# A change to a kernel

A Trainium2 kernel in raw Bass. Each change is traced through the code before it is run; then its result is given, and at the end why.

## The inputs

From the reference program:

~~~python
D_MODEL = 1024
BATCH = 1
SEQ = 256
DEPTH = 2
DEC_BATCH = 8
DEC_SEQ = 8
PAST_LEN = 2048
PAGE_SIZE = 128
N_PAIRS = DEPTH // 2
D_A = D_MODEL // 2
CONV_A = 31
D_INNER = D_MODEL
SSM_HEADDIM = 64
SSM_HEADS = D_INNER // SSM_HEADDIM
SSM_GROUPS = 2
SSM_STATE = 128
SSM_CONV = 4
CONV_DIM = D_INNER + 2 * SSM_GROUPS * SSM_STATE
SSD_CHUNK = 128
HEAD_DIM = 64
N_HEADS = (D_MODEL // 2) // HEAD_DIM
N_KV = 2
ROT_DIM = HEAD_DIM // 4
ROPE_THETA = 500000.0
IDX_HEADS = 4
IDX_DIM = 64
TOPK_MAX = 256
Q_BLOCK = 128
D_D = D_MODEL // 2
CONV_D = 3
D_FF = 2816
N_EXPERTS = 8
TOP_K = 2
EPS = 1e-6
NEG = -1e30
E_SPLIT = [D_A, D_A, D_INNER, CONV_DIM, SSM_HEADS]
O_SPLIT = [N_HEADS * HEAD_DIM, N_KV * HEAD_DIM, N_KV * HEAD_DIM, IDX_HEADS * IDX_DIM, IDX_DIM, IDX_HEADS, D_D, D_D, D_D]
E_IN = sum(E_SPLIT)
O_IN = sum(O_SPLIT)
E_MIX = D_A + D_INNER
O_MIX = N_HEADS * HEAD_DIM + D_D
kernel_name = 'hybrid_conformer_ssd_dsa_decoder_step'
F32 = jnp.float32
~~~

The reference program's inputs, by name, type and shape:

~~~text
x_prompt: float32 [1, 256, 1024]
x_sample: float32 [8, 8, 1024]
state_conv_a: float32 [1, 8, 30, 512]
state_ssm: float32 [1, 8, 16, 64, 128]
state_conv_b: float32 [1, 8, 3, 1536]
cache_k: float32 [1, 160, 128, 2, 64]
cache_v: float32 [1, 160, 128, 2, 64]
cache_kidx: float32 [1, 160, 128, 64]
state_conv_d: float32 [1, 8, 2, 512]
page_table: int32 [8, 16]
e_norm_mix: float32 [1, 1024]
e_w_in: float32 [1, 1024, 3600]
e_conv_a_w: float32 [1, 31, 512]
e_conv_a_b: float32 [1, 512]
e_ln_a_g: float32 [1, 512]
e_ln_a_b: float32 [1, 512]
e_conv_b_w: float32 [1, 4, 1536]
e_conv_b_b: float32 [1, 1536]
e_dt_bias: float32 [1, 16]
e_a_log: float32 [1, 16]
e_d_skip: float32 [1, 16]
e_ssm_norm: float32 [1, 1024]
e_w_out: float32 [1, 1536, 1024]
e_norm_ffn: float32 [1, 1024]
e_w_gate: float32 [1, 1024, 2816]
e_w_up: float32 [1, 1024, 2816]
e_w_down: float32 [1, 2816, 1024]
o_norm_mix: float32 [1, 1024]
o_w_in: float32 [1, 1024, 2628]
o_q_norm: float32 [1, 64]
o_k_norm: float32 [1, 64]
o_kidx_g: float32 [1, 64]
o_kidx_b: float32 [1, 64]
o_conv_d_w: float32 [1, 3, 512]
o_w_out: float32 [1, 1024, 1024]
o_norm_ffn: float32 [1, 1024]
o_w_router: float32 [1, 1024, 8]
o_b_router: float32 [1, 8]
o_we_gate: float32 [1, 8, 1024, 2816]
o_we_up: float32 [1, 8, 1024, 2816]
o_we_down: float32 [1, 8, 2816, 1024]
~~~

## The kernel

This version passes the check below. Parts that the changes do not touch are left out, as marked.

~~~python
from contextlib import ExitStack
import concourse.bass as bass
from concourse import mybir
from concourse.alu_op_type import AluOpType as ALU
F32 = mybir.dt.float32
I32 = mybir.dt.int32
U32 = mybir.dt.uint32
ACT = mybir.ActivationFunctionType
AX = mybir.AxisListType.X
ds = bass.ds
P = 128
D = 1024
KD = D // P
SEQ = 256
NB = 8
NT = 8
NS = NB * NT
T = SEQ + NS
TILES = [(0, 0, P), (1, P, P), (2, 2 * P, NS)]
DA = 512
CA = DA // P
WA = 31
XC = 12
WB = 4
NH = 16
HP = 64
NG = 2
NST = 128
DFF = 2816
FS = 256
NSTEP = DFF // FS
NE = 8
PAST = 2048
PAGE = 128
N_POOL = 160
NPG = PAST // PAGE
KEYS = PAST + NT
TOPP = 64
TOPS = 256
EPS = 1e-6
NEG = -1e30
TAKEN = -3e38
CAP = 128
NOVER = 2 * T // CAP - 1
NQ = 8
HD = 64
E_IN = 2 * DA + D + XC * P + NH
O_IN = 512 + 128 + 128 + 256 + 64 + 4 + 3 * DA
CONST = {}
_at = 0
for _n, _w in (("ident", 128), ("ones", 128), ("tri_p", 128), ("tri_s", 64), ("last_s", 64), ("mask_p", 128),
               ("mask_s", 64), ("causal", 512), ("new_ok", 8), ("new_neg", 8), ("cos", 24), ("sin", 24),
               ("batch", 8), ("slots", 128), ("half", 3), ("head_row", 16 * 128)):
    CONST[_n] = (_at, _w)
    _at += _w
NCONST = _at
def constants():
    import numpy as np
    c = np.zeros((P, NCONST), np.float32)
    def put(name, a):
        o, w = CONST[name]
        a = np.asarray(a, np.float32).reshape(a.shape[0], -1)
        c[:a.shape[0], o:o + a.shape[1]] = a
    i = np.arange(P)
    j = np.arange(NS)
    put("ident", np.eye(P))
    put("ones", np.ones((P, P)))
    put("tri_p", i[:, None] <= i[None, :])
# ... lines 69 to 91 left out
RING = 0
SLOT = 4096
STEP = 8 * FS * 2 + 2 * D
NSLOT = 4
TAIL = RING + 4 * SLOT
FIXED = RING + NSLOT * STEP
class Own:
    def __init__(self, eng, semaphore):
        self.eng, self.semaphore, self.n = eng, semaphore, 0
    def mark(self, ins):
        ins.then_inc(self.semaphore, 1)
        self.n += 1
    def wait(self, behind=0):
        if self.n > behind:
            self.eng.wait_ge(self.semaphore, self.n - behind)
    def link(self, ins):
        self.mark(ins)
        self.wait()
def step_program(nc, inp, out):
    with ExitStack() as ctx:
        arena = ctx.enter_context(nc.sbuf_tensor("arena", [P, 53000], F32))
        psum = ctx.enter_context(nc.psum_tensor("psum", [P, 8 * 512], F32))
        sems = {}
        def sem(name):
            if name not in sems:
                sems[name] = ctx.enter_context(nc.semaphore(name))
            return sems[name]
        where = [FIXED]
        def at(off, *dims):
            n = 1
            for d in dims:
                n *= d
            v = arena[:, off:off + n]
            if len(dims) == 2:
                v = v.rearrange("p (a b) -> p a b", a=dims[0])
            elif len(dims) == 3:
                v = v.rearrange("p (a b c) -> p a b c", a=dims[0], b=dims[1])
            elif len(dims) == 4:
                v = v.rearrange("p (a b c d) -> p a b c d", a=dims[0], b=dims[1], c=dims[2])
            return v
        def new(*dims):
            n = 1
            for d in dims:
                n *= d
            v = at(where[0], *dims)
            where[0] += n
            assert where[0] <= 53000, where[0]
            return v
        def bank(i, *dims):
            v = psum[:, 512 * i:512 * i + 512]
            if dims:
                n = 1
                for d in dims:
                    n *= d
                v = psum[:, 512 * i:512 * i + n]
                if len(dims) == 2:
                    v = v.rearrange("p (a b) -> p a b", a=dims[0])
                elif len(dims) == 3:
                    v = v.rearrange("p (a b c) -> p a b c", a=dims[0], b=dims[1])
            return v
        const = new(NCONST)
        K = {n: const[:, o:o + w] for n, (o, w) in CONST.items()}
        ident = K["ident"]
        ones = K["ones"]
        causal = K["causal"].rearrange("p (a b) -> p a b", a=2)
# ... lines 157 to 159 left out
        HEAD_ROW = FIXED + CONST["head_row"][0]
        x = new(3, D)
        HT = where[0]
# ... lines 163 to 176 left out
        FREE = where[0]
# ... lines 178 to 181 left out
        XBC = where[0]
        xbc_p = new(XC, WB - 1 + SEQ)
        xbc_s = new(XC, NB, WB - 1 + NT)
        Z = where[0]
        z = new(3, D)
        XT = where[0]
# ... lines 188 to 192 left out
        TMP = TAIL + XC * T + 3 * NG * NST
# ... lines 194 to 221 left out
        def slot(s):
            o = RING + s * STEP
            return at(o, KD, FS), at(o + KD * FS, KD, FS), at(o + 2 * KD * FS, 2, D)
# ... lines 225 to 231 left out
        WORK = where[0]
# ... lines 233 to 244 left out
        ZB = where[0]
# ... lines 246 to 253 left out
        tail_dp, tail_ds = at(ZB + 3 * 1092 + 3 * 4 * P, DA), at(ZB + 3 * 1092 + 3 * 4 * P + DA, DA)
        squares1 = at(ZB + 3 * 1092, 3, 640)
        din_t = at(ZB + 3 * 1092, CA, T)
        where[0] = ZB
        relu_s = [new(KEYS) for _ in range(2)]
        relu_p = at(ZB, 4, SEQ)
        sc_p = at(ZB + 4 * SEQ, 2, SEQ)
        kidx = [at(RING + 3 * 4096 + 1024 * i, NPG, HD) for i in range(2)]
        kidxT = [at(RING + 3 * 4096 + 2048 + 1024 * i, NPG // 2, P) for i in range(2)]
        B3 = ZB
        probs = at(B3, KEYS)
        k_pages = [at(B3 + KEYS, NPG, P), at(HEAD_ROW, NPG, P)]
        k_T = at(RING + 4 * SLOT, PAST)
        v_pages = [at(RING + 3 * 4096 + 2048 * i, NPG, P) for i in range(2)]
        probsT = at(HT, 17, P)
        probs_p = at(B3, 8, SEQ)
        probs_pT = at(HT, 8, 2, P)
        sel = at(FREE, 3, NE, CAP)
        moe_silu = at(FREE + 3 * NE * CAP, 2, CAP)
        moe_ff = at(FREE + 3 * NE * CAP + 2 * CAP, 4, CAP)
        MH = FREE + 3 * NE * CAP + 6 * CAP
        moe_h = at(MH, NE, KD, CAP)
        moe_y = at(MH, NE, D)
        xn3 = at(MH + NE * D, 3, D)
        selT = at(HT, NE, T)
        where[0] = MH + NE * D + 3 * D
        logits, routed, gate, rank = new(3, NE), new(3, NE), new(3, NE), new(3, NE)
        top, first, second = new(3, 8), new(3, NE), new(3, NE)
        top_i = new(3, 8).bitcast(U32)
        top_f = new(3, 8)
        counts, more, before = new(NE), [new(NE), new(NE)], new(NE)
        upto = [new(16), new(16)]
        over_e, over_at, over_rank = new(NOVER + 1), new(NOVER), new(3, 1)
        over_i = new(NOVER + 1).bitcast(I32)
        gap, e_gap, g_one, g_two = new(3), new(3), new(3), new(3)
        pieces1 = [(5, 512, 512), (0, 1024, 68), (1, 0, 512), (2, 1092, 512), (3, 2116, 512), (4, 1604, 512)]
        def piece1(p):
            return at(RING + p * SLOT, KD, 512)
        RSTD = [1, 6, 7, 10]
        ONCE = {
            "vector": ["dt_abs_ready", "dA_ready", "ua_centred", "ua_normed", "c_pad_ready", "dA_rows_ready",
                       "tok_cleared", "ki_centred", "din_free", "cd_last_ready", "conv_d_ready", "q_packed",
                       "sc_p_taken", "work_s_ready", "rep_ready", "bias_s_ready", "routed_ready", "gap_ready", "over_ready"
                       ],
            "scalar": ["dt_log_ready", "squares_ready", "decs_ready", "qk_squared", "ki_squared", "ws_ready",
                       "e_gap_ready"],
            "tensor": ["paramsT_mm", "dt_mm", "tails_mm", "mean_mm", "var_mm", "inter_mm", "dA_sum_mm", "stateT1_mm",
                       "wsT_mm", "isum_mm", "logits_mm", "rank_mm"],
        }
        done = {engine: 0 for engine in ONCE}
        def reached(name):
            for engine, names in ONCE.items():
                if name in names:
                    return sem(engine + "_reached"), names.index(name) + 1
        def reaches(name):
            for engine, names in ONCE.items():
                if name in names:
                    assert names[done[engine]] == name, name
                    done[engine] += 1
                    return sem(engine + "_reached"), 1
        def while_overflow(eng, body):
            eng.wait_ge(*reached("over_ready"))
            n = eng.value_load(over_i[0:1, NOVER:NOVER + 1], min_val=0, max_val=NOVER)
            with eng.Fori(0, NOVER) as w:
                with eng.If(w < n):
                    body(w)
# ... lines 320 to 326 left out
        def piece(n):
            return at(RING + (n % 4) * SLOT, 8, 512)
        @block.sync
        def _(sp):
# ... lines 331 to 342 left out
            def ff_step(names, e, j):
                g, u, dn = slot(j % NSLOT)
                for dst, name, rows_ in ((g, names[0], False), (u, names[1], False), (dn, names[2], True)):
                    w = inp[name][0] if e is None else inp[name][0, e]
                    if e is not None and not isinstance(e, int):
                        w = inp[name][0, ds(e, 1)]
                        src = (w[:, j * FS:(j + 1) * FS, :].rearrange("e (k p) n -> p (e k) n", p=P) if rows_ else
                               w[:, :, j * FS:(j + 1) * FS].rearrange("e (k p) n -> p (e k) n", p=P))
                    else:
                        src = (w[j * FS:(j + 1) * FS, :].rearrange("(k p) n -> p k n", p=P) if rows_ else
                               w[:, j * FS:(j + 1) * FS].rearrange("(k p) n -> p k n", p=P))
                    sp.dma_start(dst, src).then_inc(sem(f"weights{j % NSLOT}"), 16)
# ... lines 355 to 365 left out
            for b in range(NB):
                if b >= 2:
                    sp.wait_ge(sem("kidxT_mm"), 2 * (b - 1))
                with sp.Fori(0, NPG) as j:
                    page = sp.value_load(pages.bitcast(I32)[0:1, ds(j + b * NPG, 1)], min_val=0, max_val=N_POOL - 1)
                    sp.dma_start(kidx[b % 2][:, ds(j, 1), :], inp["cache_kidx"][0, ds(page, 1)].rearrange("a p d -> p a d")
                                 ).then_inc(sem(f"kidx{b % 2}"), 16)
            def w_out1(h, p):
                w = inp["o_w_out"][0, :, 512 * h:512 * h + 512]
                dst = piece1(p)
                for g in range(2):
                    sp.dma_start(dst[64 * g:64 * g + 64, 0:4, :],
                                 w[256 * g:256 * g + 256, :].rearrange("(r d) n -> d r n", d=HD)).then_inc(sem(f"out{h}"), 16)
                sp.dma_start(dst[:, 4:8, :], w[512:, :].rearrange("(k p) n -> p k n", p=P)).then_inc(sem(f"out{h}"), 16)
# ... lines 380 to 387 left out
            for b in range(NB):
# ... lines 389 to 391 left out
                with sp.Fori(0, NPG) as j:
                    page = sp.value_load(pages.bitcast(I32)[0:1, ds(j + b * NPG, 1)], min_val=0, max_val=N_POOL - 1)
                    sp.dma_start(k_pages[b % 2][:, ds(j, 1), :],
                                 inp["cache_k"][0, ds(page, 1)].rearrange("a p g d -> p a (g d)")
                                 ).then_inc(sem(f"kidx{b % 2}"), 16)
                    sp.dma_start(v_pages[b % 2][:, ds(j, 1), :],
                                 inp["cache_v"][0, ds(page, 1)].rearrange("a p g d -> p a (g d)")
                                 ).then_inc(sem(f"v_in{b % 2}"), 16)
            sp.wait_ge(sem("pv_mm"), NB)
# ... lines 401 to 416 left out
            def overflow(w):
                e = sp.value_load(over_i[0:1, ds(w, 1)], min_val=0, max_val=NE - 1)
                sp.wait_ge(sem("moe_down_mm"), w + NE)
                for j in range(NSTEP):
                    if j >= NSLOT:
                        sp.wait_ge(sem("ff_used"), w * NSTEP + NE * NSTEP + NSTEP + j - 3)
                    ff_step(moe_w, e, j)
# ... lines 424 to 426 left out
            def load(dst, src, signal):
                pool.dma_start(dst, src).then_inc(sem(signal), 16)
# ... lines 429 to 448 left out
            def rsqrt(dst, src, n, count):
                pool.wait_ge(sem("ms_ready"), count)
                pool.tensor_tensor(dst, src, K["half"][:, 0:1].to_broadcast([P, n]) if n > 3 else K["half"][:, 0:n],
                                   ALU.pow).then_inc(sem("rstd_ready"), 1)
# ... lines 453 to 511 left out
        def _(act):
            own = Own(act, sem("act_step"))
            def norm(k, xn=xn):
                for i, t0, n in TILES:
                    act.activation(xn[0:n, i, :], x[0:n, i, :], ACT.Square,
                                   accum_out=ss[0:n, i:i + 1]).then_inc(sem("ss_ready"), 1)
            def copy(dst, src, signal):
                act.activation(dst, src, ACT.Copy).then_inc(sem(signal), 1)
            act.wait_ge(sem("x_in"), 48)
            act.wait_ge(sem("cleared"), 2)
# ... lines 522 to 617 left out
            def silu(dst, src, gate_mm, done, value):
                act.wait_ge(sem(gate_mm), value)
                act.activation(dst, src, ACT.Silu).then_inc(sem(done), 1)
# ... lines 621 to 643 left out
            copy(v_tok, tok[:, :, 640:768], "v_ready")
            act.activation(w_idx, tok[:, :, 1088:1092], ACT.Copy,
                           scale=4 ** -0.5 * HD ** -0.5).then_inc(sem("v_ready"), 1)
            for g in range(9):
# ... lines 648 to 681 left out
            act.wait_ge(*reached("wsT_mm"))
            act.activation(ws, bank(7, 2, NS), ACT.Copy).then_inc(*reaches("ws_ready"))
            for i in range(2):
                act.wait_ge(sem("nmx_p_ready"), i + 1)
# ... lines 686 to 700 left out
                if b % 2:
                    q = b // 2
                    act.wait_ge(sem("nmx_ready"), q + 1)
                    if q:
                        act.wait_ge(sem("pt_mm"), 5 * q)
                    act.activation(probs, psum[:, 0:KEYS], ACT.Exp, bias=nmx[:, 0:1], scale=HD ** -0.5,
                                   accum_out=sums[:, 0:1]).then_inc(sem("exp_ready"), 1)
                    for g in range(5):
                        act.wait_ge(sem("pt_mm"), 5 * q + g + 1)
                        if q:
                            act.wait_ge(sem("pv_mm"), 2 * q)
                        if g < 4:
                            copy(probsT[:, 4 * g:4 * g + 4, :], bank(5 + g % 2, 4, P), "pt_ready")
                        else:
                            copy(probsT[0:NT, 16, :], bank(5)[0:NT, 0:P], "pt_ready")
            act.wait_ge(sem("x_ready"), 18)
            norm(3, xn3)
            act.wait_ge(*reached("gap_ready"))
            act.activation(e_gap, gap, ACT.Exp).then_inc(*reaches("e_gap_ready"))
            for e in range(NE):
                act.wait_ge(sem("selT_mm"), e + 1)
                copy(selT[:, e, :], bank(4 + e % 2)[:, 0:T], "selT_ready")
            def expert(n, y_out):
                for m in range(2 * NSTEP):
                    act.wait_ge(sem("ff_ready"), n * 2 * NSTEP + 2 * NSTEP + m - 1)
                    silu(moe_silu[:, m % 2, :], bank(2 + 2 * (m % 2))[:, 0:CAP], "ff_gate_mm", "ff_silu",
                         n * 2 * NSTEP + 2 * NSTEP + m + 1)
                act.wait_ge(sem("moe_down_mm"), n + 1)
                act.activation(y_out, bank(1).unsqueeze(1), ACT.Copy).then_inc(sem("moe_y1"), 1)
            with act.Fori(0, NE) as e:
                expert(e, moe_y[:, ds(e, 1), 512:1024])
            def overflow(w):
                n = w + NE
                act.wait_ge(sem("selT_mm"), n + 1)
                copy(selT[:, 0, :], bank(4)[:, 0:T], "selT_ready")
                expert(n, moe_y[:, 1:2, 512:1024])
            while_overflow(act, overflow)
        @block.tensor
        def _(pe):
            def mm(dst, w, m, start, stop):
                return pe.matmul(dst, w, m, start=start, stop=stop)
            def norm(k, xn=xn):
                for i, t0, n in TILES:
                    pe.wait_ge(sem("xn_ready"), 3 * k + i + 1)
                    for g in range(2):
                        for c in range(4):
                            ins = pe.transpose(bank(2 * i + g, 4, n)[:, c, :],
                                               xn[0:n, i, (4 * g + c) * P:(4 * g + c + 1) * P], ident[0:n, 0:n])
                        ins.then_inc(sem("xnT_mm"), 1)
            pe.wait_ge(sem("const_in"), 16)
            pe.wait_ge(sem("params_in"), 16 * 12)
            for c in range(CA):
                pe.transpose(bank(6)[:, 37 * c:37 * c + 37], param_rows[0:37, c * P:(c + 1) * P], ident[0:37, 0:37])
            for c in range(XC):
                pe.transpose(bank(6)[:, 148 + 5 * c:153 + 5 * c], param_rows[0:5, 512 + c * P:512 + (c + 1) * P],
                             ident[0:5, 0:5])
            for c in range(KD):
                ins = pe.transpose(bank(6)[:, 208 + 5 * c:213 + 5 * c],
                                   param_rows[0:5, 2048 + c * P:2048 + (c + 1) * P], ident[0:5, 0:5])
            ins.then_inc(*reaches("paramsT_mm"))
            pe.wait_ge(sem("states_in"), 48)
            for c in range(XC):
                ins = pe.transpose(bank(7)[:, 24 * c:24 * c + 24], state_b[0:24, c * P:(c + 1) * P], ident[0:24, 0:24])
            ins.then_inc(sem("stateT_mm"), 1)
            pe.wait_ge(sem("params_ready"), 3)
            pe.wait_ge(sem("halo_ready"), 1)
            for h in range(2):
                for c in range(CA):
                    ins = pe.transpose(bank(6 + h)[:, 120 * c:120 * c + 120], state_a[0:120, h, c * P:(c + 1) * P],
                                       ident[0:120, 0:120])
                ins.then_inc(sem("stateT_mm"), 1)
            norm(0)
            pe.wait_ge(sem("hT_ready"), 6)
            pe.wait_ge(sem("halo_ready"), 9)
            def arrived(n):
                pe.wait_ge(sem(f"piece{n % 4}"), 16 * (n // 4 + 1))
# ... lines 777 to 814 left out
            for c in range(CA):
                cc = slice(c * P, (c + 1) * P)
                pe.transpose(bank(3)[0:64, cc], u_last[:, c, :], ident)
                pe.transpose(bank(4)[0:30, cc], u_p[:, c, 256:286], ident)
            for c in range(XC):
                cc = slice((c % 4) * P, (c % 4 + 1) * P)
                pe.transpose(bank(5 + c // 4)[0:3, cc], xbc_p[:, c, 256:259], ident)
                ins = pe.transpose(bank(c // 4)[0:24, cc], xbc_last[:, c, :], ident)
            ins.then_inc(*reaches("tails_mm"))
            pe.wait_ge(sem("ua_ready"), CA)
# ... lines 825 to 833 left out
            for g in range(9):
# ... lines 835 to 838 left out
                for c in range(4 if k < 2 else 2):
                    ins = pe.transpose(bank([5, 6, 7, 0, 1, 2][g % 6])[0:n, c * P:(c + 1) * P],
                                       xbcT[:, 4 * k + c, t0:t0 + n], ident)
                ins.then_inc(sem("xT_mm"), 1)
            pe.wait_ge(sem("x_tok_ready"), 9)
            pe.wait_ge(*reached("dA_ready"))
            pe.wait_ge(*reached("ua_normed"))
            for i, t0, n in TILES:
# ... lines 847 to 862 left out
                for q in range(4):
                    v = bank(2 + q, 4, n)[0:n]
                    for h in range(4):
                        pe.matmul(v[:, h, :], head_row[0:16, 4 * q + h, 0:n], cumT[0:16, 0:n], start=(h == 0),
                                  stop=False, skip_group_check=True)
                    ins = pe.matmul(v, ident[0:n, 0:n], mask.unsqueeze(1).to_broadcast([n, 4, n]), start=False,
                                    stop=True, skip_group_check=True)
                    ins.then_inc(sem("arow_mm"), 1)
# ... lines 871 to 888 left out
                if i == 1:
                    pe.wait_ge(sem("p_state_ready"), 4)
                    for g in range(2):
                        for c in range(4):
                            ins = pe.transpose(bank(4 + g, 4, P)[:, c, :], p_state[:, (4 * g + c) * P:(4 * g + c + 1) * P], ident)
                        ins.then_inc(sem("p_ssmT_mm"), 1)
                if i == 2:
# ... lines 896 to 901 left out
                    for b in range(NB):
                        pe.wait_ge(sem(f"h_old{b % 2}"), 16 * (b // 2 + 1))
                        for g in range(2):
# ... lines 905 to 908 left out
                            for c in range(4):
                                ins = pe.transpose(bank(4 + g, 4, P)[:, c, :], h_old[b % 2][:, 4 * g + c, :], ident)
                            ins.then_inc(sem("h_oldT_mm"), 1)
                        pe.wait_ge(*reached("c_pad_ready"))
# ... lines 913 to 947 left out
            for m in range(2 * NSTEP + 1):
                if m < 2 * NSTEP:
# ... lines 950 to 953 left out
                    for w, b_, signal in ((g, 6, "ff_gate_mm"), (u, 7, "ff_up_mm")):
                        if m:
                            pe.wait_ge(sem("ff_silu" if b_ == 6 else "ff_ready"), m)
                        for k in range(KD):
                            ins = mm(bank(b_)[:, 0:T], w[:, k, q * P:(q + 1) * P], hT[:, k, :], k == 0, k == KD - 1)
# ... lines 959 to 983 left out
            for (p, c0, nc_), b0, signal in zip(pieces1[3:], (0, 4, 0), ("din_mm", "cg_mm", "bg_mm")):
# ... lines 985 to 995 left out
                if signal == "din_mm":
                    pe.wait_ge(sem("tok_ready"), 8)
                    pe.wait_ge(sem("rot_ready"), 3)
                    for g in range(9):
# ... lines 1000 to 1003 left out
                        for r in range(4 if k < 2 else 2):
                            src = (q_tok[0:n, i, r, :] if k == 0 else qi_tok[0:n, i, r, :] if k == 1 else
                                   tok[0:n, i, 512:640] if r == 0 else ki_tok[0:n, i, :])
                            ins = pe.transpose(bank(4 + k)[:, r * n:(r + 1) * n], src, ident[0:n, 0:n])
                        ins.then_inc(sem("rotT_mm"), 1)
            pe.wait_ge(sem("cd_ready"), 2 * CA)
            for c in range(CA):
                ins = pe.transpose(bank(7)[0:2, c * P:(c + 1) * P], cd_p[:, c, SEQ:SEQ + 2], ident)
            ins.then_inc(sem("tails1_mm"), 1)
            pe.wait_ge(*reached("cd_last_ready"))
            for c in range(CA):
                ins = pe.transpose(bank(4)[0:16, c * P:(c + 1) * P], cd_last[:, c, :], ident)
            ins.then_inc(sem("tails1_mm"), 1)
            pe.wait_ge(*reached("conv_d_ready"))
# ... lines 1018 to 1025 left out
            for b in range(NB):
                pe.wait_ge(sem(f"kidx{b % 2}"), 16 * NPG * (b // 2 + 1))
                for g in range(2):
                    if b:
                        pe.wait_ge(sem("kidxT_ready"), 2 * b - 1 + g)
                    for c in range(4):
                        j = 8 * g + 2 * c
                        ins = pe.transpose(bank(5 + g, 4, P)[:, c, :],
                                           kidx[b % 2][:, j:j + 2, :].rearrange("p a b -> p (a b)"), ident)
                    ins.then_inc(sem("kidxT_mm"), 1)
                pe.wait_ge(sem("kidxT_ready"), 2 * b + 2)
# ... lines 1037 to 1046 left out
            for g in range(2):
                ins = pe.transpose(bank(7)[:, NS * g:NS * g + NS], rep[0:NS, g, :], ident[0:NS, 0:NS])
            ins.then_inc(*reaches("wsT_mm"))
            pe.wait_ge(*reached("ws_ready"))
# ... lines 1051 to 1057 left out
            for i in range(2):
# ... lines 1059 to 1066 left out
                for q in range(4):
                    if 4 * i + q >= 2:
                        pe.wait_ge(sem("pt_prompt_ready"), 4 * i + q - 1)
                    for h in range(2 * q, 2 * q + 2):
                        for kc in range(2):
                            ins = pe.transpose(bank(4 + q % 2, 2, 2, P)[:, h % 2, kc, :], probs_p[:, h, kc * P:(kc + 1) * P], ident)
                    ins.then_inc(sem("pt_prompt_mm"), 1)
                pe.wait_ge(sem("pt_prompt_ready"), 4 * i + 4)
# ... lines 1075 to 1083 left out
            for b in range(NB):
                q = b // 2
                pe.wait_ge(sem(f"kidx{b % 2}"), 16 * NPG * (NB // 2 + b // 2 + 1))
                for g in range(4):
# ... lines 1088 to 1092 left out
                    for c in range(4):
                        ins = pe.transpose(bank(5 + g % 2, 4, P)[:, c, :], k_pages[b % 2][:, 4 * g + c, :], ident)
                    ins.then_inc(sem("kT_mm"), 1)
                if b % 2 == 0 and b:
# ... lines 1097 to 1104 left out
                if b % 2:
# ... lines 1106 to 1112 left out
                    for g in range(5):
                        if g >= 2:
                            pe.wait_ge(sem("pt_ready"), 5 * q + g - 1)
                        for c in range(4 if g < 4 else 1):
                            w = P if g < 4 else NT
                            k0 = (4 * g + c) * P
                            ins = pe.transpose(bank(5 + g % 2)[0:w, c * P:(c + 1) * P], probs[:, k0:k0 + w], ident)
                        ins.then_inc(sem("pt_mm"), 1)
                    pe.wait_ge(sem("pt_ready"), 5 * q + 5)
# ... lines 1122 to 1134 left out
            for h, p in ((0, 5), (1, 4)):
                pe.wait_ge(sem(f"out{h}"), 48)
                for i, t0, n in TILES:
                    for k in range(KD):
                        ins = mm(bank(3 * h + i)[0:n, :], mix1T[:, k, t0:t0 + n], piece1(p)[:, k, :], k == 0, k == KD - 1)
                    ins.then_inc(sem("out1_mm"), 1)
            norm(3, xn3)
            pe.wait_ge(sem("hT_ready"), 24)
            for i, t0, n in TILES:
                for k in range(KD):
                    ins = mm(bank(6)[0:n, NE * i:NE * i + NE], hT[:, k, t0:t0 + n], w_router[:, k, :], k == 0, k == KD - 1)
            ins.then_inc(*reaches("logits_mm"))
            pe.wait_ge(*reached("routed_ready"))
            for i, t0, n in TILES:
                for j in range(i + 1):
                    nj = TILES[j][2]
                    ins = mm(bank(7)[0:n, NE * i:NE * i + NE], (ones if j < i else K["tri_p"])[0:nj, 0:n],
                             routed[0:nj, j, :], j == 0, j == i)
            for j in range(3):
                nj = TILES[j][2]
                ins = mm(bank(7)[:, 3 * NE:4 * NE], ones[0:nj, :], routed[0:nj, j, :], j == 0, j == 2)
            ins.then_inc(*reaches("rank_mm"))
            def gather(n, e, banks_):
                pe.wait_ge(sem("sel_ready"), 3 * n + 3)
                for g in range(2):
                    for c in range(4):
                        for i, t0, rows_ in TILES:
                            ins = mm(bank(banks_ + g, 4, P)[:, c, :], xn3[0:rows_, i, (4 * g + c) * P:(4 * g + c + 1) * P],
                                     sel[0:rows_, i, e, :], i == 0, i == 2)
                    ins.then_inc(sem("moe_h_mm"), 1)
            def turn_sel(n, e, b_):
                pe.wait_ge(sem("gated_ready"), 3 * n + 3)
                for i, t0, rows_ in TILES:
                    ins = pe.transpose(bank(b_)[:, t0:t0 + rows_], sel[0:rows_, i, e, :], ident[0:rows_, 0:rows_])
                ins.then_inc(sem("selT_mm"), 1)
            def back(experts):
                for i, t0, rows_ in TILES:
                    for h in range(2):
                        for q, (e, at_) in enumerate(experts):
                            ins = mm(bank(2 + 2 * i + h)[0:rows_, :], selT[:, e, t0:t0 + rows_],
                                     moe_y[:, at_, 512 * h:512 * h + 512], q == 0, q == len(experts) - 1)
                        ins.then_inc(sem("back_mm"), 1)
            for e in range(NE):
                if e >= 2:
                    pe.wait_ge(sem("moe_h_ready"), 2 * e - 2)
                gather(e, e, 2 * (e % 2))
            for e in range(NE):
                if e >= 2:
                    pe.wait_ge(sem("selT_ready"), e - 1)
                turn_sel(e, e, 4 + e % 2)
            pe.wait_ge(sem("moe_h_ready"), 2 * NE)
            pe.wait_ge(sem("selT_ready"), NE)
            def expert(n, h_in):
                for m in range(2 * NSTEP + 1):
                    if m < 2 * NSTEP:
                        j, q = m // 2, m % 2
                        g, u, dn = slot(j % NSLOT)
                        loads = 3 if j % NSLOT < 3 else 2
                        if q == 0:
                            pe.wait_ge(sem(f"weights{j % NSLOT}"), n * (48 * loads) + 48 * (loads + j // NSLOT + 1))
                        if m >= 2:
                            pe.wait_ge(sem("ff_ready"), n * 2 * NSTEP + 2 * NSTEP + m - 1)
                        for w, b_, signal in ((g, 2 + 2 * q, "ff_gate_mm"), (u, 3 + 2 * q, "ff_up_mm")):
                            for k in range(KD):
                                ins = mm(bank(b_)[:, 0:CAP], w[:, k, q * P:(q + 1) * P],
                                         h_in(k), k == 0, k == KD - 1)
                            ins.then_inc(sem(signal), 1)
                    if m:
                        c = m - 1
                        dn = slot((c // 2) % NSLOT)[2]
                        pe.wait_ge(sem("ff_ready"), n * 2 * NSTEP + 2 * NSTEP + m)
                        for h in range(2):
                            ins = mm(bank(h)[0:CAP, :], moe_ff[:, c % 4, :], dn[:, c % 2, 512 * h:512 * h + 512],
                                     c == 0, c == 2 * NSTEP - 1)
                            if c % 2 and h == 1 and c < 2 * NSTEP - 1:
                                ins.then_inc(sem("ff_used"), 1)
                            elif c == 2 * NSTEP - 1:
                                ins.then_inc(sem("moe_down_mm" if h == 1 else "ff_used"), 1)
            with pe.Fori(0, NE) as e:
                expert(e, lambda k: moe_h[:, ds(e, 1), k, :].rearrange("p a b -> p (a b)"))
            pe.wait_ge(sem("moe_y0"), NE)
            pe.wait_ge(sem("moe_y1"), NE)
            back([(e, e) for e in range(NE)])
            def overflow(w):
                n = w + NE
                pe.wait_ge(sem("y_out_ready"), 6 * w + 6)
                gather(n, 0, 2)
                turn_sel(n, 0, 4)
                pe.wait_ge(sem("moe_h_ready"), 2 * n + 2)
                pe.wait_ge(sem("selT_ready"), n + 1)
                expert(n, lambda k: moe_h[:, 0, k, :])
                pe.wait_ge(sem("moe_y0"), n + 1)
                pe.wait_ge(sem("moe_y1"), n + 1)
                back([(0, 1)])
            while_overflow(pe, overflow)
        @block.vector
        def _(dve):
# ... lines 1232 to 1271 left out
            def tokens(a, c):
                return a[:, c, 0:SEQ], a[:, c, SEQ:T].rearrange("p (b t) -> p b t", b=NB)
# ... lines 1274 to 1297 left out
                def per_head(a):
                    return a[0:n].unsqueeze(2).to_broadcast([n, NH, HP])
# ... lines 1300 to 1395 left out
            def residual(first_bank, order, mm_signal, done):
                for q, (i, h) in enumerate(order):
                    n = TILES[i][2]
                    if mm_signal:
                        dve.wait_ge(sem(mm_signal), q + 1)
                    v = x[0:n, i, 512 * h:512 * h + 512]
                    dve.tensor_tensor(v, v, bank(first_bank + q)[0:n, :], ALU.add).then_inc(sem(done), 1)
# ... lines 1403 to 1482 left out
            for g in range(2):
                dve.tensor_tensor(rep[0:NS, g, :].rearrange("p (b h t) -> p b h t", b=4, h=4),
                                  ident[0:NS, 32 * g:32 * g + 32].rearrange("p (b t) -> p b t", b=4).unsqueeze(2).to_broadcast([NS, 4, 4, 8]),
                                  w_idx[0:NS, 2, :].unsqueeze(1).unsqueeze(3).to_broadcast([NS, 4, 4, 8]), ALU.mult
                                  ).then_inc(sem("wsT_ready"), 1)
            def choose(work, count):
                for _ in range(count // 8):
                    own.link(dve.max(best[0:work.shape[0]], work))
                    own.link(dve.match_replace(work, best[0:work.shape[0]], work, TAKEN))
# ... lines 1492 to 1500 left out
            for i in range(2):
                choose(sc_p[:, i, :], TOPP)
            own.link(dve.tensor_scalar(bias_p, sc_p, -2e38, NEG, ALU.is_gt, ALU.mult))
            dve.tensor_tensor(bias_p, bias_p, causal, ALU.min).then_inc(*reaches("sc_p_taken"))
            dve.wait_ge(*reached("sc_p_taken"))
# ... lines 1506 to 1525 left out
            dve.tensor_copy(rep[0:NS].rearrange("p q (b g t) -> p (q b) g t", b=2, g=8),
                            ident[0:NS, 0:NS].rearrange("p (b t) -> p b t", b=NB).unsqueeze(2).to_broadcast([NS, NB, 8, NT])
                            ).then_inc(*reaches("rep_ready"))
            dve.wait_ge(*reached("work_s_ready"))
            choose(work_s[0:NS, :], TOPS)
            dve.tensor_scalar(work_s[0:NS, :], work_s[0:NS, :], -2e38, NEG, ALU.is_gt, ALU.mult).then_inc(*reaches("bias_s_ready"))
            for q in range(NB // 2):
                dve.wait_ge(sem("masked_mm"), q + 1)
# ... lines 1534 to 1545 left out
            residual(0, [(i, h) for h in range(2) for i in range(3)], "out1_mm", "x_ready")
            norm(3, vecD[:, :, 4], xn3)
            for a in (logits, routed, gate, rank):
                own.mark(dve.memset(a.rearrange("p a b -> p (a b)"), 0.0))
# ... lines 1550 to 1563 left out
            for i in range(3):
                for k, a in ((0, first), (1, second)):
                    own.mark(dve.tensor_scalar(a[:, i, :], K["slots"][:, 0:NE], top_f[:, i, k:k + 1], None, ALU.is_equal))
            own.wait()
            own.mark(dve.tensor_tensor(routed[:, 0:2], first[:, 0:2], second[:, 0:2], ALU.add))
            dve.tensor_tensor(routed[0:NS, 2], first[0:NS, 2], second[0:NS, 2], ALU.add).then_inc(*reaches("routed_ready"))
            dve.tensor_tensor(gap, top[:, :, 1], top[:, :, 0], ALU.subtract).then_inc(*reaches("gap_ready"))
            dve.wait_ge(*reached("e_gap_ready"))
            own.link(dve.tensor_scalar(g_one, e_gap, 1.0, None, ALU.add))
            own.link(dve.reciprocal(g_one, g_one))
            own.link(dve.tensor_tensor(g_two, g_one, e_gap, ALU.mult))
            own.mark(dve.tensor_tensor(first, first, g_one.unsqueeze(2).to_broadcast([P, 3, NE]), ALU.mult))
            own.mark(dve.tensor_tensor(second, second, g_two.unsqueeze(2).to_broadcast([P, 3, NE]), ALU.mult))
            own.wait()
            own.link(dve.tensor_tensor(gate, first, second, ALU.add))
            dve.wait_ge(*reached("rank_mm"))
            own.mark(dve.tensor_scalar(rank[:, 0:2], bank(7)[:, 0:16].rearrange("p (a b) -> p a b", a=2), -1.0, None, ALU.add))
            own.mark(dve.tensor_scalar(rank[0:NS, 2], bank(7)[0:NS, 16:24], -1.0, None, ALU.add))
            own.wait()
            own.link(dve.tensor_copy(counts, bank(7)[:, 3 * NE:4 * NE]))
            own.mark(dve.tensor_scalar(more[0], counts, float(CAP), None, ALU.is_gt))
            own.mark(dve.tensor_scalar(more[1], counts, 2.0 * CAP, None, ALU.is_gt))
            own.mark(dve.memset(upto[0][:, 0:8], 0.0))
            own.mark(dve.memset(upto[1][:, 0:8], 0.0))
            own.wait()
            own.link(dve.tensor_tensor(more[0], more[0], more[1], ALU.add))
            own.link(dve.tensor_copy(upto[0][:, 8:16], more[0]))
            for k, shift in enumerate((1, 2, 4)):
                own.link(dve.tensor_tensor(upto[(k + 1) % 2][:, 8:16], upto[k % 2][:, 8:16],
                                           upto[k % 2][:, 8 - shift:16 - shift], ALU.add))
            total = upto[1][:, 8:16]
            for w in range(NOVER):
                own.mark(dve.tensor_scalar(before, total, float(w), 0.0, ALU.is_le, ALU.add, accum_out=over_e[:, w:w + 1]))
                own.wait()
                own.mark(dve.tensor_tensor(before, before, more[0], ALU.mult))
                own.wait()
                own.link(dve.reduce_sum(over_at[:, w:w + 1], before, AX))
                own.link(dve.tensor_scalar(over_at[:, w:w + 1], over_at[:, w:w + 1], -float(CAP), float(CAP * (w + 1)),
                                           ALU.mult, ALU.add))
            own.link(dve.tensor_copy(over_e[:, NOVER:NOVER + 1], total[:, 7:8]))
            dve.tensor_copy(over_i, over_e).then_inc(*reaches("over_ready"))
            def slots(rank_of, weight, e, done):
                for i, t0, n in TILES:
                    dve.tensor_scalar(sel[0:n, i, e, :], K["slots"][0:n, 0:CAP], rank_of(i)[0:n], weight(i)[0:n],
                                      ALU.is_equal, ALU.mult).then_inc(sem(done), 1)
            def column(a, e):
                return lambda i: a[:, i, e:e + 1] if isinstance(e, int) else a[:, i, ds(e, 1)]
            def slot_features(n, e, banks_):
                for g in range(2):
                    dve.wait_ge(sem("moe_h_mm"), 2 * n + g + 1)
                    dve.tensor_tensor(moe_h[:, e, 4 * g:4 * g + 4, :], bank(banks_ + g, 4, P)[:, :, 0:CAP],
                                      vecD[:, 4 * g:4 * g + 4, 4:5].to_broadcast([P, 4, CAP]), ALU.mult
                                      ).then_inc(sem("moe_h_ready"), 1)
            def expert(n, y_out):
                for m in range(2 * NSTEP):
                    dve.wait_ge(sem("ff_up_mm"), n * 2 * NSTEP + 2 * NSTEP + m + 1)
                    dve.wait_ge(sem("ff_silu"), n * 2 * NSTEP + 2 * NSTEP + m + 1)
                    dve.tensor_tensor(moe_ff[:, m % 4, :], moe_silu[:, m % 2, :], bank(3 + 2 * (m % 2))[:, 0:CAP],
                                      ALU.mult).then_inc(sem("ff_ready"), 1)
                dve.wait_ge(sem("moe_down_mm"), n + 1)
                dve.tensor_copy(y_out, bank(0).unsqueeze(1)).then_inc(sem("moe_y0"), 1)
            for e in range(NE):
                slots(column(rank, e), column(routed, e), e, "sel_ready")
            for e in range(NE):
                slot_features(e, e, 2 * (e % 2))
            for e in range(NE):
                slots(column(rank, e), column(gate, e), e, "gated_ready")
            with dve.Fori(0, NE) as e:
                expert(e, moe_y[:, ds(e, 1), 0:512])
            order = [(i, h) for i in range(3) for h in range(2)]
            residual(2, order, "back_mm", "y_out_ready")
            def overflow(w):
                n = w + NE
                e = dve.value_load(over_i[0:1, ds(w, 1)], min_val=0, max_val=NE - 1)
                dve.tensor_tensor(over_rank, rank[:, :, ds(e, 1)], over_at[:, ds(w, 1)].unsqueeze(1).to_broadcast([P, 3, 1]),
                                  ALU.subtract).then_inc(sem("over_step"), 1)
                dve.wait_ge(sem("over_step"), w + 1)
                slots(lambda i: over_rank[:, i, :], column(routed, e), 0, "sel_ready")
                slot_features(n, 0, 2)
                slots(lambda i: over_rank[:, i, :], column(gate, e), 0, "gated_ready")
                expert(n, moe_y[:, 1:2, 0:512])
                for q, (i, h) in enumerate(order):
                    rows_ = TILES[i][2]
                    dve.wait_ge(sem("back_mm"), 6 * w + 7 + q)
                    v = x[0:rows_, i, 512 * h:512 * h + 512]
                    ins = dve.tensor_tensor(v, v, bank(2 + q)[0:rows_, :], ALU.add)
                    ins.then_inc(sem("y_out_ready"), 1)
            while_overflow(dve, overflow)
INS = ['x_prompt', 'x_sample', 'state_conv_a', 'state_ssm', 'state_conv_b', 'cache_k', 'cache_v', 'cache_kidx',
       'state_conv_d', 'page_table', 'e_norm_mix', 'e_w_in', 'e_conv_a_w', 'e_conv_a_b', 'e_ln_a_g', 'e_ln_a_b',
       'e_conv_b_w', 'e_conv_b_b', 'e_dt_bias', 'e_a_log', 'e_d_skip', 'e_ssm_norm', 'e_w_out', 'e_norm_ffn',
       'e_w_gate', 'e_w_up', 'e_w_down', 'o_norm_mix', 'o_w_in', 'o_q_norm', 'o_k_norm', 'o_kidx_g', 'o_kidx_b',
       'o_conv_d_w', 'o_w_out', 'o_norm_ffn', 'o_w_router', 'o_b_router', 'o_we_gate', 'o_we_up', 'o_we_down']
OUTS = [("y_prompt", (1, SEQ, D)), ("y_sample", (NB, NT, D)), ("p_conv_a", (1, 1, WA - 1, DA)),
        ("p_ssm", (1, 1, NH, HP, NST)), ("p_conv_b", (1, 1, WB - 1, XC * P)), ("p_k", (1, 1, SEQ, 2, HD)),
        ("p_v", (1, 1, SEQ, 2, HD)), ("p_kidx", (1, 1, SEQ, HD)), ("p_conv_d", (1, 1, 2, DA)),
        ("s_conv_a", (1, NB, WA - 1, DA)), ("s_ssm", (1, NB, NH, HP, NST)), ("s_conv_b", (1, NB, WB - 1, XC * P)),
        ("s_k", (1, NB, NT, 2, HD)), ("s_v", (1, NB, NT, 2, HD)), ("s_kidx", (1, NB, NT, HD)),
        ("s_conv_d", (1, NB, 2, DA))]
def kernel(**inputs):
    import numpy as np
    from concourse import bacc
# ... lines 1666 to 1670 left out
    inp = {n: nc.dram_tensor(n, a.shape, mybir.dt.from_np(a.dtype), kind="ExternalInput").ap()
           for n, a in arrays.items()}
    out = {n: nc.dram_tensor(n, s, F32, kind="ExternalOutput").ap() for n, s in OUTS}
# ... lines 1674 to 1677 left out
~~~

## The check

Each version is built for the chip and then run in the instruction-level simulator with its race detector on. The run must end, and the outputs must be finite and agree with the reference within bounds. A version can fail by a data race, a semaphore race, a deadlock, NaN or inf, wrong values, a read of memory that it has not written, or a refusal by the build. The simulator fills memory that was never written with NaN and refuses most reads of bytes that still belong to an earlier tile. The race detector takes semaphore waits and drains, with what follows from them, as order. Queue order serves between TensorE's matmuls and transposes, except in the row-tile case below; on another engine it does not order a compute instruction's write after an earlier compute instruction's read, whatever the distance. It also counts as data races, when nothing orders them, two engines on one PSUM bank and 32-partition quadrant, reads included; two matmuls from different row tiles of one tiling mode into one bank and quadrant; and two Pool instructions in which different Q7 cores both read or both write the same 16 partitions, the cores being counted from each operand's start partition. A wait on an engine's compute instruction covers its earlier compute instructions. Most reads of SBUF or PSUM bytes last written under another tensor's name are refused, padding included.

## Change 1, to the kernel above

~~~diff
--- before.py
+++ after.py
@@ -40,8 +40,9 @@
 EPS = 1e-6
 NEG = -1e30
 TAKEN = -3e38
-CAP = 128
-NOVER = 2 * T // CAP - 1
+CAP = 104
+NBLOCK = -(-T // CAP)
+NOVER = (2 * T - 1) // CAP
 NQ = 8
 HD = 64
 E_IN = 2 * DA + D + XC * P + NH
@@ -281,7 +282,7 @@
         top, first, second = new(3, 8), new(3, NE), new(3, NE)
         top_i = new(3, 8).bitcast(U32)
         top_f = new(3, 8)
-        counts, more, before = new(NE), [new(NE), new(NE)], new(NE)
+        counts, more, before = new(NE), [new(NE) for _ in range(NBLOCK - 1)], new(NE)
         upto = [new(16), new(16)]
         over_e, over_at, over_rank = new(NOVER + 1), new(NOVER), new(3, 1)
         over_i = new(NOVER + 1).bitcast(I32)
@@ -719,21 +720,21 @@
             act.activation(e_gap, gap, ACT.Exp).then_inc(*reaches("e_gap_ready"))
             for e in range(NE):
                 act.wait_ge(sem("selT_mm"), e + 1)
-                copy(selT[:, e, :], bank(4 + e % 2)[:, 0:T], "selT_ready")
+                copy(selT[0:CAP, e, :], bank(4 + e % 2)[0:CAP, 0:T], "selT_ready")
             def expert(n, y_out):
                 for m in range(2 * NSTEP):
                     act.wait_ge(sem("ff_ready"), n * 2 * NSTEP + 2 * NSTEP + m - 1)
                     silu(moe_silu[:, m % 2, :], bank(2 + 2 * (m % 2))[:, 0:CAP], "ff_gate_mm", "ff_silu",
                          n * 2 * NSTEP + 2 * NSTEP + m + 1)
                 act.wait_ge(sem("moe_down_mm"), n + 1)
-                act.activation(y_out, bank(1).unsqueeze(1), ACT.Copy).then_inc(sem("moe_y1"), 1)
+                act.activation(y_out, bank(1)[0:CAP].unsqueeze(1), ACT.Copy).then_inc(sem("moe_y1"), 1)
             with act.Fori(0, NE) as e:
-                expert(e, moe_y[:, ds(e, 1), 512:1024])
+                expert(e, moe_y[0:CAP, ds(e, 1), 512:1024])
             def overflow(w):
                 n = w + NE
                 act.wait_ge(sem("selT_mm"), n + 1)
-                copy(selT[:, 0, :], bank(4)[:, 0:T], "selT_ready")
-                expert(n, moe_y[:, 1:2, 512:1024])
+                copy(selT[0:CAP, 0, :], bank(4)[0:CAP, 0:T], "selT_ready")
+                expert(n, moe_y[0:CAP, 1:2, 512:1024])
             while_overflow(act, overflow)
         @block.tensor
         def _(pe):
@@ -1159,20 +1160,20 @@
                 for g in range(2):
                     for c in range(4):
                         for i, t0, rows_ in TILES:
-                            ins = mm(bank(banks_ + g, 4, P)[:, c, :], xn3[0:rows_, i, (4 * g + c) * P:(4 * g + c + 1) * P],
+                            ins = mm(bank(banks_ + g, 4, P)[:, c, 0:CAP], xn3[0:rows_, i, (4 * g + c) * P:(4 * g + c + 1) * P],
                                      sel[0:rows_, i, e, :], i == 0, i == 2)
                     ins.then_inc(sem("moe_h_mm"), 1)
             def turn_sel(n, e, b_):
                 pe.wait_ge(sem("gated_ready"), 3 * n + 3)
                 for i, t0, rows_ in TILES:
-                    ins = pe.transpose(bank(b_)[:, t0:t0 + rows_], sel[0:rows_, i, e, :], ident[0:rows_, 0:rows_])
+                    ins = pe.transpose(bank(b_)[0:CAP, t0:t0 + rows_], sel[0:rows_, i, e, :], ident[0:rows_, 0:rows_])
                 ins.then_inc(sem("selT_mm"), 1)
             def back(experts):
                 for i, t0, rows_ in TILES:
                     for h in range(2):
                         for q, (e, at_) in enumerate(experts):
-                            ins = mm(bank(2 + 2 * i + h)[0:rows_, :], selT[:, e, t0:t0 + rows_],
-                                     moe_y[:, at_, 512 * h:512 * h + 512], q == 0, q == len(experts) - 1)
+                            ins = mm(bank(2 + 2 * i + h)[0:rows_, :], selT[0:CAP, e, t0:t0 + rows_],
+                                     moe_y[0:CAP, at_, 512 * h:512 * h + 512], q == 0, q == len(experts) - 1)
                         ins.then_inc(sem("back_mm"), 1)
             for e in range(NE):
                 if e >= 2:
@@ -1582,11 +1583,13 @@
             own.wait()
             own.link(dve.tensor_copy(counts, bank(7)[:, 3 * NE:4 * NE]))
             own.mark(dve.tensor_scalar(more[0], counts, float(CAP), None, ALU.is_gt))
-            own.mark(dve.tensor_scalar(more[1], counts, 2.0 * CAP, None, ALU.is_gt))
+            for k in range(2, NBLOCK):
+                own.mark(dve.tensor_scalar(more[k - 1], counts, float(k * CAP), None, ALU.is_gt))
             own.mark(dve.memset(upto[0][:, 0:8], 0.0))
             own.mark(dve.memset(upto[1][:, 0:8], 0.0))
             own.wait()
-            own.link(dve.tensor_tensor(more[0], more[0], more[1], ALU.add))
+            for k in range(2, NBLOCK):
+                own.link(dve.tensor_tensor(more[0], more[0], more[k - 1], ALU.add))
             own.link(dve.tensor_copy(upto[0][:, 8:16], more[0]))
             for k, shift in enumerate((1, 2, 4)):
                 own.link(dve.tensor_tensor(upto[(k + 1) % 2][:, 8:16], upto[k % 2][:, 8:16],
@@ -1621,7 +1624,7 @@
                     dve.tensor_tensor(moe_ff[:, m % 4, :], moe_silu[:, m % 2, :], bank(3 + 2 * (m % 2))[:, 0:CAP],
                                       ALU.mult).then_inc(sem("ff_ready"), 1)
                 dve.wait_ge(sem("moe_down_mm"), n + 1)
-                dve.tensor_copy(y_out, bank(0).unsqueeze(1)).then_inc(sem("moe_y0"), 1)
+                dve.tensor_copy(y_out, bank(0)[0:CAP].unsqueeze(1)).then_inc(sem("moe_y0"), 1)
             for e in range(NE):
                 slots(column(rank, e), column(routed, e), e, "sel_ready")
             for e in range(NE):
@@ -1629,7 +1632,7 @@
             for e in range(NE):
                 slots(column(rank, e), column(gate, e), e, "gated_ready")
             with dve.Fori(0, NE) as e:
-                expert(e, moe_y[:, ds(e, 1), 0:512])
+                expert(e, moe_y[0:CAP, ds(e, 1), 0:512])
             order = [(i, h) for i in range(3) for h in range(2)]
             residual(2, order, "back_mm", "y_out_ready")
             def overflow(w):
@@ -1641,7 +1644,7 @@
                 slots(lambda i: over_rank[:, i, :], column(routed, e), 0, "sel_ready")
                 slot_features(n, 0, 2)
                 slots(lambda i: over_rank[:, i, :], column(gate, e), 0, "gated_ready")
-                expert(n, moe_y[:, 1:2, 0:512])
+                expert(n, moe_y[0:CAP, 1:2, 0:512])
                 for q, (i, h) in enumerate(order):
                     rows_ = TILES[i][2]
                     dve.wait_ge(sem("back_mm"), 6 * w + 7 + q)
~~~

### Trace

1. The hunks, in order.
   - Constants: `CAP` 128 to 104, new `NBLOCK`, `NOVER` rewritten. `CAP` also sizes `sel`, `moe_silu`, `moe_ff`, `MH`, `moe_h` and the reads of `K["slots"]`.
   - `more`: a list of `NBLOCK - 1` buffers.
   - Scalar engine: the `selT` copies and the `moe_y` right halves are limited to partitions 0:CAP (banks 4, 5 and 1).
   - Tensor engine: `gather` writes columns 0:CAP of each 128-wide group; `turn_sel` writes partitions 0:CAP; `back` contracts over 0:CAP.
   - Vector engine: threshold loops over `more`; the `moe_y` left halves are limited to 0:CAP (bank 0).

2. Constants. T = 256 + 64 = 320. `NBLOCK = -(-320 // 104)` = 4. `NOVER = 639 // 104` = 6. An expert holding c > 0 tokens needs floor((c-1)/104) extra blocks. The counts sum to 640 and none exceeds 320. Two experts at 313 give 3 + 3 = 6, and three at 209 give 2 + 2 + 2 = 6. For m non-empty experts, with m at least 2, the sum is at most (640 - m)/104, below 7. Six overflow rounds suffice.

3. The `more` chain. The list has 3 buffers. `more[0]` compares with 104; k = 2 and 3 fill `more[1]` with 208 and `more[2]` with 312. The marks are covered by `own.wait()`. The sum loop then links `more[0] += more[1]` and `more[0] += more[2]`, each link waiting for its own increment, so each read-modify-write is ordered. A count of 320 gives 3 extra blocks. The scan goes upto[0] to upto[1] to upto[0] to upto[1], and `total = upto[1][:, 8:16]` still matches. The rest of the list index range is in bounds.

4. Overflow table. `over_e` has 7 words and `over_at` 6. Loop w = 0..5 fills `over_e[:, 0:6]`; column 6 gets `total[:, 7:8]`. `while_overflow` loads column `NOVER` = 6 with maximum 6. The offset formula uses `-CAP` and `CAP*(w+1)`, consistent with the new block size. Semaphore formulas use w + NE and do not contain `NOVER`.

5. Space. `MH - FREE` was 30·128 = 3840 words and is now 30·104 = 3120, down 720. The added small buffers are 8 + 2 + 2 + 2 = 14 words. The total shrinks. `xn3` stays at `MH + NE * D`, beyond both `moe_h` and `moe_y`. It moves 720 words lower; the scalar engine's printed `act.wait_ge(sem("x_ready"), 18)` precedes `norm(3, xn3)`, by which time the output projection's matmuls are done. Some of the other owners of those bytes are in lines left out.

6. Shapes in `gather`. The output is `[:, c, 0:CAP]`, 128 by 104. The moving operand `sel[0:rows_, i, e, :]` is 104 wide. The third column group starts at 256 and ends at 360, inside the bank. `slot_features` reads `[:, :, 0:CAP]`, exactly the written columns, into `moe_h[:, e, 4g:4g+4, :]` of 104 columns. Each column group closes before the next one's start flag clears the bank's bits, so the clearing described in the Trainium skill's page "PSUM — Partial Sum Buffer" harms no open sum.

7. Shapes in `turn_sel`, `expert` and `back`. The transpose turns [rows, 104] into [104, rows]. `selT[0:CAP]` is written by the matching copy. The down matmul writes `bank(h)[0:CAP, :]` from a 104-column stationary operand. Both copies read `bank(0)[0:CAP]` and `bank(1)[0:CAP]`, into `moe_y[0:CAP, ...]`. `back` reads partitions 0:104 of both operands. No unwritten partition is read. All starts are partition 0, so no quadrant question arises.

8. Do `moe_h` and `moe_y` still overlay safely? The lines are `moe_h = at(MH, NE, KD, CAP)` and `moe_y = at(MH, NE, D)`. Before the change, one expert took 8·128 = 1024 words in each view, so `moe_y[e]` lay exactly over `moe_h[e]`, dead by then. Now `moe_h[e]` starts at MH + 832e, while `moe_y[e]` starts at MH + 1024e.
   - e = 0: `moe_y[0]` is MH+0..1023; `moe_h[1]` is MH+832..1663. The scalar half, 512..1023, covers words 832..1023, which hold feature group k = 0 (832..935) and most of k = 1 (936..1039).
   - e = 2: `moe_y[2]` is 2048..3071; `moe_h[3]` is 2496..3327. Both halves hit it.
   - e = 3: `moe_y[3]` is 3072..4095; it covers `moe_h[4]` (3328..4159) up to word 4095.
   - e = 7: `moe_y[7]` is 7168..8191, past all of `moe_h`, which ends at 6656.

9. What orders these accesses for e = 0 and 1? The scalar engine does `act.wait_ge(sem("moe_down_mm"), n + 1)`, value 1, then writes `moe_y[0:104, 0, 512:1024]` and increments `moe_y1`. The tensor engine, having issued that last down matmul, enters expert 1. At m = 0, `q == 0` and slot 0 gives one wait: `weights0` at 1·144 + 48·(3+0+1) = 336. The `ff_ready` wait needs `m >= 2`, so none applies at m = 0. It then reads `h_in(0)` = `moe_h[:, 1, 0, :]`, words 832..935. The `moe_y1` wait comes only after the whole `Fori`.

10. Could the weight semaphore carry the order indirectly? The weights come from the sync queue, whose printed overflow waits name `ff_used` and `moe_down_mm`, both raised by the tensor engine, and `ff_step` waits on nothing itself. The main-loop waits are in lines left out. Nothing printed makes a weight load wait for `moe_y1`, and the passing version needed no such order, since expert 1's features were disjoint from `moe_y[0]`. Thus the scalar write and the tensor reads of `moe_h[1]` at m = 0 stand unordered. The Trainium skill's architecture page states that engines run in parallel and synchronize only through semaphores.

11. Later reads. At m = 2, `ff_ready` at 44 + 44 + 1 = 89 is expert 1's first product, which follows `ff_silu`, issued behind the scalar copy. Those reads are ordered, but after the overwrite. They multiply by expert 0's output in place of features. So the values are wrong even if the timing at m = 0 is kind. Overflow rounds use `moe_h[:, 0]` (0..831) and `moe_y[:, 1]` (1024..2047), disjoint.

12. Weighing. Arithmetic, shapes and space close. The mismatched strides, 832 against 1024, leave a write after read on shared SBUF bytes with no wait between the scalar and tensor engines, in the unconditional expert loop. The race detector should meet it at expert 1, on any schedule. Wrong values follow from the same overlap, but would be found at the final comparison. The forecast is a data race, with wrong values as the lesser alternative.

Verdict before the run: it fails with a data race (chance of passing: 3 in 100).

### Result

The version failed with a data race.

~~~text
RaceCondition: Single-core race (core 0)
READ(arena) without proper synchronization with prior op WRITE(arena) which is Activation instruction #372, but this READ is only synchronized with Activation instructions through #371.
Prior Instruction I-2145 : ACT Activation out=[dt.float32@arena_set:R[Activation_tmp_2143][[53000, 104], [1, 512]]] in=[dt.float32@psum_set+512:[[4096, 104], [1, 512]], 0, 1, 0] func=ActivationFunctionType.Copy  update:S[moe_y1]++1
Current Instruction I-5311 :  PE Matmult out=[dt.float32@psum_set+1024:[[4096, 128], [1, 104]]] in=[dt.float32@arena_set:R[PE_tmp_5309][[53000, 128], [1, 104]], dt.float32@arena_set:[[53000, 128], [1, 128]]] start_tensor_calc=True stop_tensor_calc=False tile_size=(128, 128) tile_position=(0, 0) 
~~~

## Trying a fix

Steps 8 to 10 found this. WRITE #372 (I-2145) is the bank 1 copy (`psum_set+512`) into `moe_y`, raising `moe_y1`. I-5311 is the m = 0, k = 0 gate matmul into bank 2, reading `moe_h` 104 wide. The repair must give both views one expert stride, 1024 words.

~~~diff
--- before.py
+++ after.py
@@ -274,5 +274,5 @@
         moe_ff = at(FREE + 3 * NE * CAP + 2 * CAP, 4, CAP)
         MH = FREE + 3 * NE * CAP + 6 * CAP
-        moe_h = at(MH, NE, KD, CAP)
+        moe_h = at(MH, NE, KD, P)[:, :, :, 0:CAP]
         moe_y = at(MH, NE, D)
         xn3 = at(MH + NE * D, 3, D)
~~~

With `moe_h[e]` and `moe_y[e]` both inside MH + 1024e to MH + 1024e + 1023, a copy for one expert cannot touch the next expert's features. `moe_h` now ends at MH + 8192 at most, where `xn3` starts, so space is unchanged. The padded view keeps every shape; its 104-word runs step by 128. The remaining risks are a refused slice or collapse of the view, and a fault in back or the overflow rounds, not reached before. Chance of passing: 90 in 100.

The patched version passed the check.

The run confirms that the shared stride clears the data race and that outputs agree; the patched version was not run on a chip. The patch cures the overlap, adds no wait and gives up no part of the change: `moe_y` already needed those 8192 words. "must give both views one expert stride" is too strong as a rule, since bytes of their own for `moe_y` would also do where the arena has room for them. Whether the inputs entered an overflow round is not shown.

## Why change 1 failed

Before the change no wait kept a result copy off the next expert's features; the layout did. With `CAP` = 128 one expert took 1024 words in both views, so `moe_y[e]` fell only on `moe_h[e]`, already used. With 832 against 1024 a copy reaches features not yet read, and only a semaphore could hold it back until they are read, for the architecture page says that engines synchronize only through semaphores; so a chip would be harmed too (not run).

The trace in hindsight. The forecast was right. Step 8 decided it, setting 832 against 1024; step 9 found the missing wait, and its 1·144 + 48·4 = 336 recounts.

Step 11 is false in "`ff_ready` at 44 + 44 + 1 = 89": `2 * NSTEP` is 22, so the value is 22 + 22 + 1 = 45. That value is first awaited at m = 1, before the down matmul but after the gate and up reads of m = 1, so these are unordered too. Its point about m = 2 holds. Step 12 calls the hazard a write after read; the message reports a read after the earlier write.

Steps 5 and 10 leaned on left-out lines. The result settles step 10's doubt: the weight loads carry no order from that scalar write. The patched version passed with the rest of the change in place, step 5's move of `xn3` by 720 words included. The message does not print the expert number.

To carry over. When a change shrinks a size constant, recompute the stride of each view that overlays the same memory: an in-place handover per expert holds while each result falls only on inputs already read, as it does when both strides match. Where it reaches the inputs of later experts (here `moe_y[4]`, 4096..5119, reaches both `moe_h[5]` and `moe_h[6]`, which starts at 4992), change the layout, as the patch does, or, if those reads do not need the writer's own later work, let a wait hold the writer back until all of those are read.
